# A change to a kernel

A Trainium2 kernel in Tile. Each change is traced through the code before it is run; then its result is given, and at the end why.

## The inputs

From the reference program:

~~~python
D_MODEL = 2048
BATCH = 1
SEQ = 256
DEPTH = 1
D_MLSTM = D_MODEL // 2
N_MLSTM_HEADS = 4
DV_HEAD = D_MLSTM // N_MLSTM_HEADS
DQK_HEAD = DV_HEAD // 2
D_QK = N_MLSTM_HEADS * DQK_HEAD
MLSTM_CHUNK = 128
CONV_WIDTH = 4
D_GMLP = D_MODEL - D_MLSTM
N_GMLP_GROUPS = 8
GMLP_GROUP = D_GMLP // N_GMLP_GROUPS
SPATIAL_CHUNK = 128
D_FF = 5632
N_SUBLAYERS = 3
N_MOD = 3
EPS = 1e-6
D_IN = 2 * D_QK + 2 * D_MLSTM + 2 * N_MLSTM_HEADS + 2 * D_GMLP
SPLITS = tuple(np.cumsum([D_QK, D_QK, D_MLSTM, D_MLSTM, N_MLSTM_HEADS, N_MLSTM_HEADS, D_GMLP])[:].tolist())
kernel_name = "hymba_style_mlstm_gmlp_macaron_adaln"
_first_inputs = setup_inputs
_narrow_inputs = setup_inputs
~~~

The reference program's inputs, by name, type and shape:

~~~text
x: float32 [1, 256, 2048]
c: float32 [1, 2048]
w_ada: float32 [1, 2048, 18432]
b_ada: float32 [1, 18432]
g_pre: float32 [1, 3, 2048]
g_post: float32 [1, 3, 2048]
w_ff_gate: float32 [1, 2, 2048, 5632]
w_ff_up: float32 [1, 2, 2048, 5632]
w_ff_down: float32 [1, 2, 5632, 2048]
w_in: float32 [1, 2048, 5128]
conv_w: float32 [1, 4, 1024]
conv_b: float32 [1, 1024]
b_igate: float32 [1, 4]
b_fgate: float32 [1, 4]
g_mhnorm: float32 [1, 4, 256]
gmlp_ln_g: float32 [1, 1024]
gmlp_ln_b: float32 [1, 1024]
w_spatial: float32 [1, 8, 128, 128]
b_spatial: float32 [1, 8, 128]
w_out: float32 [1, 2048, 2048]
~~~

## The kernel

This version passes the check below.

~~~python
from contextlib import ExitStack
import concourse.bass as bass
import concourse.tile as tile
from concourse import mybir
from concourse.masks import make_identity
from concourse._compat import with_exitstack
F32 = mybir.dt.float32
F32R = mybir.dt.float32r
AF = mybir.ActivationFunctionType
ALU = mybir.AluOpType
AX = mybir.AxisListType
P = 128
D = 2048
S = 256
NT = S // P
NK = D // P
FF = 5632
FB = 512
NBLK = FF // FB
EPS = 1e-6
H = 4
DV = 256
DM = 1024
BIG = 1.0e30
Q0, K0, V0, O0, G0, U0, GV0 = 0, 512, 1024, 2048, 3072, 3080, 4104
@with_exitstack
def tile_layer(
    ctx: ExitStack,
    tc: tile.TileContext,
    x, c, w_ada, b_ada, g_pre, g_post, w_ff_gate, w_ff_up, w_ff_down, w_in,
    conv_w, conv_b, b_igate, b_fgate, g_mhnorm, gmlp_ln_g, gmlp_ln_b,
    w_spatial, b_spatial, w_out, out,
):
    nc = tc.nc
    x, out, c = x[0], out[0], c[0]
    w_ada, b_ada, g_pre, g_post = w_ada[0], b_ada[0], g_pre[0], g_post[0]
    w_ff_gate, w_ff_up, w_ff_down = w_ff_gate[0], w_ff_up[0], w_ff_down[0]
    w_in, w_out, conv_w, conv_b = w_in[0], w_out[0], conv_w[0], conv_b[0]
    b_igate, b_fgate, g_mhnorm = b_igate[0], b_fgate[0], g_mhnorm[0]
    gmlp_ln_g, gmlp_ln_b = gmlp_ln_g[0], gmlp_ln_b[0]
    w_spatial, b_spatial = w_spatial[0], b_spatial[0]
    cpool = ctx.enter_context(tc.tile_pool(name="cpool", bufs=1))
    rawp = ctx.enter_context(tc.tile_pool(name="rawp", bufs=5))
    wsp = ctx.enter_context(tc.tile_pool(name="wsp", bufs=3))
    big = ctx.enter_context(tc.tile_pool(name="big", bufs=1))
    tp = ctx.enter_context(tc.tile_pool(name="tp", bufs=6))
    adap = ctx.enter_context(tc.tile_pool(name="adap", bufs=2))
    sm = ctx.enter_context(tc.tile_pool(name="sm", bufs=2))
    psp = ctx.enter_context(tc.tile_pool(name="psp", bufs=8, space=bass.MemoryType.PSUM))
    uid = [0]
    def nm(s):
        uid[0] += 1
        return f"{s}_{uid[0]}"
    def ps():
        return psp.tile([P, 512], F32, tag="ps", name=nm("ps"))
    def t2(shape=(P, 512), dtype=F32):
        return tp.tile(list(shape), dtype, tag="t2", name=nm("t2"))
    def small(shape, tag):
        return sm.tile(list(shape), F32, tag=tag, name=nm(tag))
    free_slots = list(range(9))
    class Half:
        def __init__(self, t):
            self.t = xt[:, t, :]
        def free(self):
            pass
    class Slot:
        def __init__(self, shape, dtype=F32):
            self.i = free_slots.pop(0)
            self.t = big.tile(list(shape), dtype, tag=f"s{self.i}", name=nm("big"))
        def free(self):
            free_slots.append(self.i)
    ident = cpool.tile([P, P], F32, name="ident")
    make_identity(nc, ident)
    ones = cpool.tile([P, P], F32, name="ones")
    nc.gpsimd.memset(ones, 1.0)
    nhalf = cpool.tile([P, 8], F32, name="nhalf")
    nc.gpsimd.memset(nhalf, -0.5)
    xt = cpool.tile([P, NT, D], F32, name="xt")
    v2r, v1r = t2((64, P)), t2((P, P))
    nc.sync.dma_start(xt[:, 0, :], x[0:P, :])
    nc.sync.dma_start(v2r[0:16], c.rearrange("(k p) -> k p", p=P))
    nc.sync.dma_start(xt[:, 1, :], x[P:2 * P, :])
    nc.sync.dma_start(v2r[16:64], g_pre.rearrange("j (k p) -> (j k) p", p=P))
    nc.sync.dma_start(v1r, b_ada[0:P * P].rearrange("(k p) -> k p", p=P))
    v1 = cpool.tile([P, P], F32, name="v1")
    v2 = cpool.tile([P, 64], F32, name="v2")
    v3 = cpool.tile([P, 48], F32, name="v3")
    cs = cpool.tile([P, NK], F32, name="cs")
    pt = ps()
    nc.tensor.transpose(pt[:, 0:64], v2r, ident[0:64, 0:64])
    nc.scalar.activation(cs, pt[:, 0:16], AF.Silu)
    nc.vector.tensor_copy(v2, pt[:, 0:64])
    pt = ps()
    nc.tensor.transpose(pt[:, 0:P], v1r, ident)
    nc.vector.tensor_copy(v1, pt[:, 0:P])
    hh = cpool.tile([P, NK, S], F32R, name="hh")
    hl = cpool.tile([P, NK, S], F32R, name="hl")
    am = cpool.tile([P, 3, NK], F32, name="am")
    bm = cpool.tile([P, 3, NK], F32, name="bm")
    gg = [None]
    last_split = [None]
    def behind(ins, other):
        if other is not None:
            tc.add_manual_dep(ins.ins, other.ins.name, mybir.DependencyInfo(
                mybir.DependencyClass.NoSync, mybir.DependencyReason.DATA), reason="order")
    def ada_sums(runs, n):
        acc = adap.tile([P, 2, 512], F32, tag="acc", name=nm("acc"))
        nk = 1024 // n
        for k0 in range(0, NK, nk):
            raw = rawp.tile([P, nk, 2, n], F32, tag="raw", name=nm("raw"))
            if runs[1] == runs[0] + n:
                nc.sync.dma_start(
                    raw.rearrange("p k r n -> p k (r n)"),
                    w_ada[k0 * P:(k0 + nk) * P, runs[0]:runs[0] + 2 * n].rearrange("(k p) n -> p k n", p=P))
            else:
                for r in range(2):
                    nc.sync.dma_start(
                        raw[:, :, r, :], w_ada[k0 * P:(k0 + nk) * P, runs[r]:runs[r] + n].rearrange(
                            "(k p) n -> p k n", p=P))
            yield acc
            first = last_split[0]
            for j in range(nk):
                k = k0 + j
                for r in range(2):
                    a = acc[:, r, 0:n]
                    if k == 0:
                        ins = nc.vector.tensor_scalar(a, raw[:, j, r, :], cs[:, 0:1], None, op0=ALU.mult)
                    else:
                        ins = nc.vector.scalar_tensor_tensor(
                            a, raw[:, j, r, :], cs[:, k:k + 1], a, op0=ALU.mult, op1=ALU.add)
                    behind(ins, first)
                    first = None
    def ada_cols(a, r, c0, n):
        sub, kind = r // 3, r % 3
        m0, m = c0 // P, n // P
        pa = ps()
        for i in range(m):
            nc.tensor.transpose(pa[:, i * P:(i + 1) * P], a[:, i * P:(i + 1) * P], ident)
        bias = v1[:, r * NK + m0:r * NK + m0 + m]
        dst = (bm if kind == 0 else am)[:, sub, m0:m0 + m]
        nc.vector.tensor_reduce(out=dst, in_=pa[:, 0:n].rearrange("p (m k) -> p m k", k=P), axis=AX.X, op=ALU.add)
        if kind == 0:
            nc.vector.tensor_tensor(out=dst, in0=dst, in1=bias, op=ALU.add)
        else:
            nc.vector.scalar_tensor_tensor(dst, dst, 1.0, bias, op0=ALU.add, op1=ALU.add)
            gp = v2[:, 16 + sub * NK + m0:16 + sub * NK + m0 + m]
            nc.vector.tensor_tensor(out=dst, in0=dst, in1=gp, op=ALU.mult)
    def ada_row(a, sub, c0):
        if gg[0] is None:
            gg[0] = Slot((P, D))
        br = t2((1, 512))
        nc.sync.dma_start(br, b_ada[(3 * sub + 2) * D + c0:(3 * sub + 2) * D + c0 + 512].unsqueeze(0))
        gpb = t2()
        nc.sync.dma_start(gpb, g_post[sub, c0:c0 + 512].partition_broadcast(P))
        nc.vector.tensor_tensor(out=a[0:1, :], in0=a[0:1, :], in1=br, op=ALU.add)
        yield
        pa = ps()
        nc.tensor.matmul(pa, ones, a, start=True, stop=True)
        nc.vector.scalar_tensor_tensor(
            gg[0].t[:, c0:c0 + 512], pa, 0.5 if sub != 1 else 1.0, gpb, op0=ALU.mult, op1=ALU.mult)
        yield
    def ada_unit(r, half):
        c0 = half * 1024
        for acc in ada_sums((r * D + c0, r * D + c0 + 512), 512):
            yield
        for i in range(2):
            if r % 3 == 2:
                pending.append(ada_row(acc[:, i, :], r // 3, c0 + i * 512))
            else:
                later(ada_cols, acc[:, i, :], r, c0 + i * 512, 512)
    class Side:
        def __init__(self, units, n_main):
            self.gens = [ada_unit(r, half) for r, half in units]
            self.rate = 8.0 * len(units) / max(1, n_main)
            self.credit = 0.0
        def step(self):
            self.credit += self.rate
            while self.credit >= 1.0 and self.gens:
                self.credit -= 1.0
                self._one()
        def _one(self):
            while self.gens:
                try:
                    next(self.gens[0])
                    return
                except StopIteration:
                    self.gens.pop(0)
        def drain(self):
            while self.gens:
                self._one()
            flush()
    side = [None]
    pending = []
    def later(fn, *args):
        def one():
            fn(*args)
            yield
        pending.append(one())
    def pump():
        while pending:
            g = pending.pop(0)
            try:
                next(g)
            except StopIteration:
                continue
            pending.insert(0, g)
            return
    def flush():
        while pending:
            pump()
    FULL = [(0, 4, 0), (4, 4, 4), (8, 4, 8), (12, 4, 12)]
    def load_w(src, k0, nk, c0, w):
        raw = rawp.tile([P, 4, 512], F32, tag="raw", name=nm("raw"))
        nc.sync.dma_start(
            raw[:, 0:nk, 0:w], src[k0 * P:(k0 + nk) * P, c0:c0 + w].rearrange("(k p) n -> p k n", p=P))
        return raw
    def split_w(rawv, slot, w, after):
        if slot is None:
            wh = wsp.tile([P, 2, 512], F32R, tag="wh", name=nm("wh"))
            wl = wsp.tile([P, 2, 512], F32R, tag="wl", name=nm("wl"))
        else:
            wh, wl = slot.t[:, 0], slot.t[:, 1]
        wh, wl = wh[:, :, 0:w], wl[:, :, 0:w]
        nc.scalar.copy(wh, rawv)
        last_split[0] = nc.vector.tensor_tensor(out=wl, in0=rawv, in1=wh.bitcast(F32), op=ALU.subtract)
        behind(last_split[0], after)
        return wh, wl
    def w_tiles(src, segs, c0, slots=(), w=512, after=None):
        i = 0
        for k0, nk, at in segs:
            raw = load_w(src, at, nk, c0, w)
            for half in range(nk // 2):
                wh, wl = split_w(raw[:, 2 * half:2 * half + 2, 0:w], slots[i] if i < len(slots) else None, w,
                                 after if i > 1 else None)
                i += 1
                for j in range(2):
                    yield k0 + half * 2 + j, wh[:, j, :], wl[:, j, :]
                pump()
            if side[0] is not None:
                side[0].step()
    def mm3(o, lh, ll, rh, rl, start, stop):
        nc.tensor.matmul(o, lh, rh, start=start, stop=False, skip_group_check=True)
        nc.tensor.matmul(o, lh, rl, start=False, stop=False, skip_group_check=True)
        nc.tensor.matmul(o, ll, rh, start=False, stop=stop, skip_group_check=True)
    def hold(src, segs, c0, w=512, after=None):
        n = sum(nk for _, nk, _ in segs) // 2
        slots = [None] * min(n, 3) + [Slot((P, 2, 2, 512), F32R) for _ in range(n - 3)]
        return list(w_tiles(src, segs, c0, slots, w, after)), slots[3:]
    def proj_t(src, c0, segs=FULL, banks=None, first=0):
        banks = banks or [ps(), ps()]
        last = segs[-1][0] + segs[-1][1] - 1
        for k, wh, wl in w_tiles(src, segs, c0):
            for m in range(4):
                o = banks[m // 2][:, (m % 2) * S:(m % 2 + 1) * S]
                mm3(o, wh[:, m * P:(m + 1) * P], wl[:, m * P:(m + 1) * P],
                    hh[:, k, :], hl[:, k, :], k == first and m % 2 == 0, k == last)
        return banks
    def tok_mm(k, wh, wl, t, bank):
        mm3(bank, hh[:, k, t * P:(t + 1) * P], hl[:, k, t * P:(t + 1) * P], wh, wl, k == 0, k == NK - 1)
    def proj_tok(src, c0, begun=None, w=512):
        banks, done = begun or ([ps(), ps()], 0)
        for k, wh, wl in w_tiles(src, FULL[done:], c0, w=w):
            for t in range(NT):
                tok_mm(k, wh, wl, t, banks[t][:, 0:w])
        return banks
    def split_act(dh, dl, src):
        nc.scalar.copy(dh, src)
        return nc.vector.tensor_tensor(out=dl, in0=src, in1=dh.bitcast(F32), op=ALU.subtract)
    def rstd_of(parts, n, width):
        ssum = small((P, 1), "ssum")
        if width > 1:
            nc.vector.tensor_reduce(out=ssum, in_=parts, axis=AX.X, op=ALU.add)
            src = ssum
        else:
            src = parts
        me = small((P, 1), "me")
        nc.vector.tensor_scalar(me, src, 1.0 / n, EPS, op0=ALU.mult, op1=ALU.add)
        r = small((P, 1), "rstd")
        nc.gpsimd.tensor_tensor(out=r, in0=me, in1=nhalf[:, 0:1], op=ALU.pow)
        return r
    def sumsq(dst, src):
        junk = t2()
        nc.scalar.activation(junk, src, AF.Square, accum_out=dst)
    def modulate(sub, k0, nk, src, n0, n1, act):
        w = n1 - n0
        hp = t2()[:, 0:nk * w].rearrange("p (k s) -> p k s", s=w)
        for j in range(nk):
            a, b = am[:, sub, k0 + j:k0 + j + 1], bm[:, sub, k0 + j:k0 + j + 1]
            sv = src[:, j * w:(j + 1) * w]
            if act:
                nc.scalar.activation(hp[:, j, :], sv, AF.Identity, bias=b, scale=a)
            else:
                nc.vector.tensor_scalar(hp[:, j, :], sv, a, b, op0=ALU.mult, op1=ALU.add)
        return split_act(hh[:, k0:k0 + nk, n0:n1], hl[:, k0:k0 + nk, n0:n1], hp)
    def x_sumsq(t):
        xp = small((P, 4), "xp")
        for q in range(4):
            sumsq(xp[:, q:q + 1], xt[:, t, q * 512:(q + 1) * 512])
        return rstd_of(xp, D, 4)
    def normed(t, q, r):
        n = t2()
        nc.vector.tensor_scalar(n, xt[:, t, q * 512:(q + 1) * 512], r, None, op0=ALU.mult)
        return n
    def to_h(sub, t, q, n, between=None):
        pn = ps()
        for j in range(4):
            nc.tensor.transpose(pn[:, j * P:(j + 1) * P], n[:, j * P:(j + 1) * P], ident)
        for i in range(0, 4, 2):
            ins = modulate(sub, q * 4 + i, 2, pn[:, i * P:], t * P, (t + 1) * P, q % 2 == 1)
            if between:
                between()
                between = None
        return ins
    def pre_norm_q(sub, q, rs, act=False):
        modulate_q(sub, q, transposed_q(q, rs), act)
    def transposed_q(q, rs):
        ns = [normed(t, q, rs[t]) for t in range(NT)]
        pns = []
        for k2 in range(2):
            pn = ps()
            for j in range(2):
                for t in range(NT):
                    nc.tensor.transpose(
                        pn[:, j * S + t * P:j * S + (t + 1) * P],
                        ns[t][:, (k2 * 2 + j) * P:(k2 * 2 + j + 1) * P], ident)
            pns.append(pn)
        return pns
    def modulate_q(sub, q, pns, act):
        for k2 in range(2):
            modulate(sub, q * 4 + k2 * 2, 2, pns[k2], 0, S, act or k2 == 1)
    def post_norm_t(y, yp, t, z3, last, xin):
        r = rstd_of(yp[t], D, 4)
        xp = small((P, 4), "xp")
        for q in range(4):
            c0 = q * 512
            nc.vector.scalar_tensor_tensor(
                xt[:, t, c0:c0 + 512], z3 if q == 3 else y[t].t[:, c0:c0 + 512], r, xin[t].t[:, c0:c0 + 512],
                op0=ALU.mult, op1=ALU.add)
            if last:
                nc.sync.dma_start(out[t * P:(t + 1) * P, c0:c0 + 512], xt[:, t, c0:c0 + 512])
            else:
                sumsq(xp[:, q:q + 1], xt[:, t, c0:c0 + 512])
        return None if last else rstd_of(xp, D, 4)
    def times_gg(y, t, q, src=None):
        ys = y[t].t[:, q * 512:(q + 1) * 512]
        z = t2() if q == 3 else ys
        nc.vector.tensor_tensor(out=z, in0=ys if src is None else src, in1=gg[0].t[:, q * 512:(q + 1) * 512], op=ALU.mult)
        return z
    def boundary(last_mm, evac, times_g, xin, y, yp, free, nxt, src=None, c0=None, w=512):
        last_mm(0)
        evac(0)
        z0 = times_g(0)
        if nxt is None:
            post_norm_t(y, yp, 0, z0, True, xin)
            last_mm(1)
            evac(1)
            z1 = times_g(1)
            post_norm_t(y, yp, 1, z1, True, xin)
            return None
        r0 = post_norm_t(y, yp, 0, z0, False, xin)
        n0 = [normed(0, q, r0) for q in range(2)]
        last_mm(1)
        for s_ in free:
            s_.free()
        banks = [ps(), ps()]
        evac(1)
        z1 = []
        ins = to_h(nxt, 0, 0, n0[0], lambda: z1.append(times_g(1)))
        kept, slots = hold(src, FULL[:2], c0, w=w, after=ins)
        to_h(nxt, 0, 1, n0[1])
        for k, wh, wl in kept:
            tok_mm(k, wh, wl, 0, banks[0][:, 0:w])
        r1 = post_norm_t(y, yp, 1, z1[0], False, xin)
        n1 = [normed(1, q, r1) for q in range(2)]
        to_h(nxt, 1, 0, n1[0])
        to_h(nxt, 1, 1, n1[1])
        for k, wh, wl in kept[:4]:
            tok_mm(k, wh, wl, 1, banks[1][:, 0:w])
        pre_norm_q(nxt, 2, (r0, r1))
        for k, wh, wl in kept[4:]:
            tok_mm(k, wh, wl, 1, banks[1][:, 0:w])
        pre_norm_q(nxt, 3, (r0, r1))
        for s_ in slots + y + xin + gg:
            s_.free()
        gg[0] = None
        return banks, 2
    def swiglu_evac(g, gb, ub):
        for i in range(2):
            sg, gt = t2(), t2()
            nc.scalar.activation(sg, gb[i], AF.Silu)
            nc.vector.tensor_tensor(out=gt, in0=sg, in1=ub[i], op=ALU.mult)
            split_act(g.t[:, 0, 2 * i:2 * i + 2, :], g.t[:, 1, 2 * i:2 * i + 2, :],
                      gt.rearrange("p (k s) -> p k s", s=S))
            yield
    def swiglu_sum(gb, ub, part):
        pv = part.t.rearrange("p k s -> p (k s)")
        gts = []
        for i in range(2):
            sg, gt = t2(), t2()
            nc.vector.tensor_tensor(out=sg, in0=pv[:, i * 512:(i + 1) * 512], in1=gb[i], op=ALU.add)
            nc.scalar.activation(sg, sg, AF.Silu)
            nc.vector.tensor_tensor(out=gt, in0=pv[:, 1024 + i * 512:1024 + (i + 1) * 512], in1=ub[i], op=ALU.add)
            nc.vector.tensor_tensor(out=gt, in0=sg, in1=gt, op=ALU.mult)
            gts.append(gt)
        part.free()
        g = Slot((P, 2, 4, S), F32R)
        for i in range(2):
            split_act(g.t[:, 0, 2 * i:2 * i + 2, :], g.t[:, 1, 2 * i:2 * i + 2, :],
                      gts[i].rearrange("p (k s) -> p k s", s=S))
        return g
    def swiglu_tok(g, gb, ub):
        gts = []
        for t in range(NT):
            sg, gt = t2(), t2()
            nc.scalar.activation(sg, gb[t], AF.Silu)
            nc.vector.tensor_tensor(out=gt, in0=sg, in1=ub[t], op=ALU.mult)
            gts.append(gt)
        yield
        for i in range(2):
            pg = ps()
            for j in range(2):
                for t in range(NT):
                    m = 2 * i + j
                    nc.tensor.transpose(pg[:, j * S + t * P:j * S + (t + 1) * P], gts[t][:, m * P:(m + 1) * P], ident)
            split_act(g.t[:, 0, 2 * i:2 * i + 2, :], g.t[:, 1, 2 * i:2 * i + 2, :],
                      pg.rearrange("p (k s) -> p k s", s=S))
            yield
    def ffn(idx, supers, begun, xin, nxt, nxt_src=None, nxt_c0=None, nxt_w=512):
        y = None
        yp = [small((P, 4), f"yp{t}") for t in range(NT)]
        def evac_y(si, q, t, bank):
            ys = y[t].t[:, q * 512:(q + 1) * 512]
            if si == 0:
                nc.scalar.copy(ys, bank)
            else:
                nc.vector.tensor_tensor(out=ys, in0=ys, in1=bank, op=ALU.add)
            if si == len(supers) - 1:
                sumsq(yp[t][:, q:q + 1], ys)
        for si, blocks in enumerate(supers):
            gs = []
            n = len(blocks)
            for b, segs, part, banks in blocks:
                if si == 0 and begun is not None and not gs:
                    gb = proj_tok(w_ff_gate[idx], b * FB, begun)
                    ub = proj_tok(w_ff_up[idx], b * FB)
                elif part is not None:
                    gb = proj_t(w_ff_gate[idx], b * FB, segs, None, segs[0][0])
                    ub = proj_t(w_ff_up[idx], b * FB, segs, None, segs[0][0])
                    flush()
                    gs.append(swiglu_sum(gb, ub, part))
                    continue
                else:
                    gb = proj_t(w_ff_gate[idx], b * FB, segs, banks and banks[0])
                    ub = proj_t(w_ff_up[idx], b * FB, segs, banks and banks[1])
                flush()
                gs.append(Slot((P, 2, 4, S), F32R))
                ev = swiglu_tok if si == 0 and begun is not None and len(gs) == 1 else swiglu_evac
                pending.append(ev(gs[-1], gb, ub))
            if y is None:
                y = [Slot((P, D)) for _ in range(NT)] if xin[0].__class__ is Half else [Half(t) for t in range(NT)]
            rows = [(4 * i, 4, 4 * b[0]) for i, b in enumerate(blocks)]
            def mms(k, wh, wl, t):
                g = gs[k // 4].t
                mm3(banks[t], g[:, 0, k % 4, t * P:(t + 1) * P], g[:, 1, k % 4, t * P:(t + 1) * P],
                    wh, wl, k == 0, k == 4 * n - 1)
            for q in range(4):
                banks = [ps(), ps()]
                if si == len(supers) - 1 and q == 2:
                    for s_ in xin:
                        s_.t
                if si == len(supers) - 1 and q == 3:
                    flush()
                    if side[0] is not None:
                        side[0].drain()
                    kept, slots = hold(w_ff_down[idx], rows, q * 512)
                    def last_mm(t):
                        for k, wh, wl in kept:
                            mms(k, wh, wl, t)
                    return boundary(last_mm, lambda t: evac_y(si, q, t, banks[t]), lambda t: times_gg(y, t, q), xin, y, yp, slots + gs,
                                    nxt, nxt_src, nxt_c0, nxt_w)
                else:
                    for k, wh, wl in w_tiles(w_ff_down[idx], rows, q * 512):
                        for t in range(NT):
                            mms(k, wh, wl, t)
                    for t in range(NT):
                        later(evac_y, si, q, t, banks[t])
                        if si == len(supers) - 1:
                            later(times_gg, y, t, q)
            if si < len(supers) - 1:
                for g in gs:
                    g.free()
    gate_up = (w_ff_gate[0], w_ff_up[0])
    rs = [x_sumsq(t) for t in range(NT)]
    def ada_pair(c0, n):
        for acc in ada_sums((D + c0, c0), n):
            yield
        for i in range(2):
            ada_cols(acc[:, i, 0:n], 1 - i, c0, n)
    pns = transposed_q(0, rs)
    for _ in ada_pair(0, 512):
        pass
    modulate_q(0, 0, pns, True)
    def spill(part, u, banks):
        for i in range(2):
            nc.scalar.copy(part.t.rearrange("p k s -> p (k s)")[:, u * 1024 + i * 512:u * 1024 + (i + 1) * 512],
                           banks[i])
            yield
    class First:
        def __init__(self):
            self.credit = 0.0
            self.rate = 0.9
            self.q = 1
            self.gen = ada_pair(512, 512)
        def step(self):
            self.credit += self.rate
            while self.credit >= 1.0 and self.gen:
                self.credit -= 1.0
                self.one()
        def one(self):
            try:
                next(self.gen)
            except StopIteration:
                pre_norm_q(0, self.q, rs, True)
                self.q += 1
                self.gen = ada_pair(self.q * 512, 512) if self.q < 4 else None
                self.one() if self.gen else None
        def until(self, q):
            while self.q <= q:
                self.one()
    first = First()
    side[0] = first
    supers = [[], [], []]
    for bs, n in (((0, 1, 2, 3, 4), 1), ((5, 6, 7), 2)):
        first.until(n - 1)
        for b in bs:
            part = Slot((P, 8, S))
            supers[0 if n == 2 else 1 if b < 4 else 2].append((b, FULL[n:], part, None))
            for u in range(2):
                pending.append(spill(part, u, proj_t(gate_up[u], b * FB, FULL[:n])))
        first.rate = 0.8
    first.until(2)
    banks = [proj_t(gate_up[u], 8 * FB, FULL[:3]) for u in range(2)]
    supers[0].insert(0, (8, FULL[3:], None, banks))
    first.until(3)
    flush()
    supers[2] += [(b, FULL, None, None) for b in (9, 10)]
    side[0] = Side([(r, i) for r in (3, 4, 6) for i in range(2)] + [(7, 0), (2, 0), (2, 1)], 97)
    class Reload:
        def __init__(self, t):
            self.slot = None
            self.t_ = t
        @property
        def t(self):
            if self.slot is None:
                self.slot = Slot((P, D))
                nc.sync.dma_start(self.slot.t, x[self.t_ * P:(self.t_ + 1) * P, :])
            return self.slot.t
        def free(self):
            self.slot.free()
    xin = [Reload(t) for t in range(NT)]
    blocks = [(4718, 410), (4308, 410), (3896, 412), (3484, 412), (G0, 412)]
    begun = ffn(0, supers, None, xin, 1, w_in, *blocks[0])
    side[0] = None
    mix_side = Side([(5, 0), (5, 1), (7, 1)], 42)
    v3r = t2((48, P))
    nc.sync.dma_start(v3r[0:32], conv_w.rearrange("j (k p) -> (j k) p", p=P))
    nc.sync.dma_start(v3r[32:40], conv_b.rearrange("(k p) -> k p", p=P))
    nc.sync.dma_start(v3r[40:48], b_spatial)
    pt = ps()
    nc.tensor.transpose(pt[:, 0:48], v3r, ident[0:48, 0:48])
    nc.vector.tensor_copy(v3, pt[:, 0:48])
    lng = Slot((P, 2, DM))
    nc.sync.dma_start(lng.t[:, 0, :], gmlp_ln_g.partition_broadcast(P))
    nc.sync.dma_start(lng.t[:, 1, :], gmlp_ln_b.partition_broadcast(P))
    wst_s = Slot((P, 8, P))
    wst = wst_s.t
    wspr = Slot((P, 8, P))
    nc.sync.dma_start(wspr.t, w_spatial.rearrange("g t s -> t g s"))
    for i in range(2):
        pw = ps()
        for j in range(4):
            nc.tensor.transpose(pw[:, j * P:(j + 1) * P], wspr.t[:, i * 4 + j, :], ident)
        nc.scalar.copy(wst[:, i * 4:i * 4 + 4, :], pw.rearrange("p (g t) -> p g t", t=P))
    nc.gpsimd.affine_select(out=wst, in_=wst, pattern=[[0, 8], [1, P]], compare_op=ALU.is_ge,
                            fill=0.0, base=0, channel_multiplier=-1)
    wspr.free()
    gbias = cpool.tile([P, 8], F32, name="gbias")
    nc.sync.dma_start(gbias[:, 0:4], b_igate.partition_broadcast(P))
    nc.sync.dma_start(gbias[:, 4:8], b_fgate.partition_broadcast(P))
    gv = Slot((P, NT, DM))
    gu = Slot((P, NT, DM))
    gx = cpool.tile([P, NT, 8], F32, name="gx")
    def part_of(c0, w, lo, n):
        a, b = max(c0, lo), min(c0 + w, lo + n)
        return (a - c0, b - c0, a - lo, b - lo) if a < b else None
    def gated_norm(t):
        st = small((P, 2, 6), "bst")
        for i in range(2):
            nc.vector.bn_stats(out=st[:, i, :], in_=gv.t[:, t, i * 512:(i + 1) * 512])
        mv = small((P, 2), "bmv")
        nc.vector.bn_aggr(out=mv, in_=st)
        ve = small((P, 1), "bve")
        nc.vector.tensor_scalar(ve, mv[:, 1:2], EPS, None, op0=ALU.add)
        r = small((P, 1), "brs")
        nc.gpsimd.tensor_tensor(out=r, in0=ve, in1=nhalf[:, 0:1], op=ALU.pow)
        yield
        for i in range(2):
            gvs = gv.t[:, t, i * 512:(i + 1) * 512]
            nc.vector.tensor_scalar(gvs, gvs, mv[:, 0:1], r, op0=ALU.subtract, op1=ALU.mult)
            nc.vector.tensor_tensor(out=gvs, in0=gvs, in1=lng.t[:, 0, i * 512:(i + 1) * 512], op=ALU.mult)
            nc.vector.tensor_tensor(out=gvs, in0=gvs, in1=lng.t[:, 1, i * 512:(i + 1) * 512], op=ALU.add)
            yield
    for i, (c0, w) in enumerate(blocks):
        banks = proj_tok(w_in, c0, begun if i == 0 else None, w)
        side[0] = mix_side
        for t in range(NT):
            for lo, dst in ((GV0, gv), (U0, gu)):
                pt_ = part_of(c0, w, lo, DM)
                if pt_:
                    nc.scalar.activation(dst.t[:, t, pt_[2]:pt_[3]], banks[t][:, pt_[0]:pt_[1]], AF.Gelu_apprx_tanh)
            pt_ = part_of(c0, w, G0, 8)
            if pt_:
                nc.vector.tensor_tensor(out=gx[:, t, :], in0=banks[t][:, 0:8], in1=gbias, op=ALU.add)
        if i == 2:
            for t in range(NT):
                pending.append(gated_norm(t))
    flush()
    lng.free()
    ea = cpool.tile([P, NT, 4], F32, name="ea")
    lf = cpool.tile([P, NT, 4], F32, name="lf")
    ai = cpool.tile([P, NT, 4], F32, name="ai")
    a0b = cpool.tile([P, 4], F32, name="a0b")
    mprev = cpool.tile([P, 4], F32, name="mprev")
    em = cpool.tile([P, 8], F32, name="em")
    pp_s = Slot((P, 13, P))
    pp = pp_s.t[:, 0:12, :].rearrange("p (h a) l -> p h a l", a=3)
    umask = pp_s.t[:, 12, :]
    nc.gpsimd.affine_select(out=umask, in_=ones, pattern=[[1, P]], compare_op=ALU.is_ge,
                            fill=0.0, base=0, channel_multiplier=-1)
    def gates():
        nc.vector.scalar_tensor_tensor(ea, gx[:, :, 4:8], -1.0, gx[:, :, 4:8], op0=ALU.mult, op1=ALU.max)
        nc.scalar.activation(ea, ea, AF.Exp, scale=-1.0)
        nc.scalar.activation(ea, ea, AF.Ln, bias=1.0)
        nc.vector.tensor_scalar(lf, gx[:, :, 4:8], 0.0, None, op0=ALU.min)
        nc.vector.tensor_tensor(out=lf, in0=lf, in1=ea, op=ALU.subtract)
        yield
        dus = []
        for t in range(NT):
            du = t2()
            nc.vector.tensor_tensor(
                out=du.rearrange("p (h l) -> p h l", l=P), in0=umask.unsqueeze(1).to_broadcast([P, 4, P]),
                in1=lf[:, t, :].unsqueeze(2).to_broadcast([P, 4, P]), op=ALU.mult)
            dus.append(du)
        yield
        pb = ps()
        nc.tensor.matmul(pb[:, 0:8], umask, lf.rearrange("p t h -> p (t h)"), start=True, stop=True)
        nc.vector.tensor_tensor(out=ai, in0=gx[:, :, 0:4], in1=pb[:, 0:8].rearrange("p (t h) -> p t h", h=4),
                                op=ALU.subtract)
        dis = []
        for t in range(NT):
            di = t2()
            nc.vector.tensor_tensor(
                out=di.rearrange("p (h l) -> p h l", l=P), in0=ident.unsqueeze(1).to_broadcast([P, 4, P]),
                in1=ai[:, t, :].unsqueeze(2).to_broadcast([P, 4, P]), op=ALU.mult)
            dis.append(di)
        yield
        for t in range(NT):
            pbr, par = ps(), ps()
            nc.tensor.matmul(pbr, ones, dus[t], start=True, stop=True)
            nc.tensor.matmul(par, ones, dis[t], start=True, stop=True)
            ar, br, mr = t2(), t2(), t2()
            nc.scalar.copy(ar, par)
            nc.scalar.copy(br, pbr)
            yield
            for h in range(H):
                sl = slice(h * P, (h + 1) * P)
                nc.vector.tensor_tensor_scan(mr[:, sl], ar[:, sl], ar[:, sl],
                                             0.0 if t == 0 else mprev[:, h:h + 1], op0=ALU.max, op1=ALU.max)
            br3 = br.rearrange("p (h l) -> p h l", l=P)
            mr3 = mr.rearrange("p (h l) -> p h l", l=P)
            mm_ = t2()
            nc.gpsimd.affine_select(out=mm_.rearrange("p (h l) -> p h l", l=P), in_=mr3,
                                    pattern=[[0, 4], [1, P]], compare_op=ALU.is_ge, fill=BIG,
                                    base=0, channel_multiplier=-1)
            if t == 0:
                nc.vector.tensor_tensor(out=mprev, in0=br3[:, :, P - 1], in1=mr3[:, :, P - 1], op=ALU.add)
                nc.vector.tensor_tensor(out=a0b, in0=ai[:, 0, :], in1=br3[:, :, P - 1], op=ALU.add)
            mt = t2()
            nc.vector.tensor_tensor(out=mt, in0=mr, in1=br, op=ALU.add)
            for h in range(H):
                sl = slice(h * P, (h + 1) * P)
                nc.scalar.activation(pp[:, h, 2 * t, :], mm_[:, sl], AF.Exp, bias=ai[:, t, h:h + 1], scale=-1.0)
                if t == 1:
                    nc.scalar.activation(pp[:, h, 1, :], mr[:, sl], AF.Exp, bias=a0b[:, h:h + 1], scale=-1.0)
            yield
            pe = ps()
            for h in range(H):
                nc.tensor.transpose(pe[:, h * P:(h + 1) * P], mt[:, h * P:(h + 1) * P], ident)
            nc.scalar.activation(em[:, t * 4:t * 4 + 4], pe.rearrange("p (h l) -> p h l", l=P)[:, :, 0], AF.Exp,
                                 scale=-1.0)
            yield
    cat = [None] * 4
    def to_cat(src, base, k2):
        pc = ps()
        for j in range(2):
            k = k2 * 2 + j
            for t in range(NT):
                nc.tensor.transpose(pc[:, j * S + t * P:j * S + (t + 1) * P], src.t[:, t, k * P:(k + 1) * P], ident)
        split_act(cat[base].t[:, k2 * 2:k2 * 2 + 2, :], cat[base + 1].t[:, k2 * 2:k2 * 2 + 2, :],
                  pc.rearrange("p (k s) -> p k s", s=S))
    def spatial():
        for i in range(2):
            for t in range(NT):
                pz = ps()
                for j in range(4):
                    g = i * 4 + j
                    nc.tensor.matmul(pz[:, j * P:(j + 1) * P], wst[:, g, :], gv.t[:, t, g * P:(g + 1) * P],
                                     start=True, stop=True)
                for j in range(4):
                    g = i * 4 + j
                    us = gu.t[:, t, g * P:(g + 1) * P]
                    nc.vector.scalar_tensor_tensor(us, pz[:, j * P:(j + 1) * P], v3[:, 40 + g:41 + g], us,
                                                   op0=ALU.add, op1=ALU.mult)
                yield
        gv.free()
        wst_s.free()
        cat[2], cat[3] = Slot((P, 8, S), F32R), Slot((P, 8, S), F32R)
        for k2 in range(4):
            to_cat(gu, 2, k2)
            yield
        gu.free()
    qk = Slot((P, 8, S))
    def conv(i, banks):
        for m in range(4):
            ch = i * 4 + m
            srcp = banks[m // 2][:, (m % 2) * S:(m % 2 + 1) * S]
            dst = qk.t[:, ch, :]
            nc.vector.tensor_scalar(dst, srcp, v3[:, 24 + ch:25 + ch], v3[:, 32 + ch:33 + ch],
                                    op0=ALU.mult, op1=ALU.add)
            for j in (2, 1, 0):
                sh = 3 - j
                nc.vector.scalar_tensor_tensor(
                    dst[:, sh:S], srcp[:, 0:S - sh], v3[:, j * 8 + ch:j * 8 + ch + 1], dst[:, sh:S],
                    op0=ALU.mult, op1=ALU.add)
            nc.scalar.activation(dst, dst, AF.Silu)
            if m % 2:
                yield
    pending.append(gates())
    pending.append(spatial())
    for i in range(2):
        banks = proj_t(w_in, i * 512)
        pending.insert(0, conv(i, banks))
    vv = Slot((P, NT, DM))
    def v_half(i):
        banks = proj_tok(w_in, V0 + i * 512)
        for t in range(NT):
            nc.scalar.copy(vv.t[:, t, i * 512:(i + 1) * 512], banks[t])
    v_half(0)
    flush()
    sps = []
    def scores():
        for h in range(H):
            pS = ps()
            nc.tensor.matmul(pS[:, 0:S], qk.t[:, 4 + h, 0:P], qk.t[:, h, :], start=True, stop=True)
            nc.tensor.matmul(pS[:, S:S + P], qk.t[:, 4 + h, P:S], qk.t[:, h, P:S], start=True, stop=True)
            sp = t2((P, 384))
            nc.vector.scalar_tensor_tensor(
                sp, pS[:, 0:384], float(P) ** -0.5, pp[:, h, :, :].rearrange("p a l -> p (a l)"),
                op0=ALU.mult, op1=ALU.mult)
            sps.append(sp)
            yield
    pending.append(scores())
    v_half(1)
    flush()
    qk.free()
    pp_s.free()
    so = Slot((P, NT, DM))
    gmb = Slot((P, DM))
    nc.sync.dma_start(gmb.t, g_mhnorm.rearrange("h e -> (h e)").partition_broadcast(P))
    num = Slot((P, NT, DM))
    nsq = cpool.tile([P, NT, 4], F32, name="nsq")
    rec = cpool.tile([P, 8], F32, name="rec")
    qv = cpool.tile([P, 8], F32, name="qv")
    fac = cpool.tile([P, 8], F32, name="fac")
    def values():
        pd = ps()
        for h in range(H):
            sp = sps[h]
            hs = slice(h * DV, (h + 1) * DV)
            pn = ps()
            nc.tensor.matmul(pn[:, 0:DV], sp[:, 0:P], vv.t[:, 0, hs], start=True, stop=True)
            nc.tensor.matmul(pn[:, DV:2 * DV], sp[:, P:2 * P], vv.t[:, 0, hs], start=True, stop=False)
            nc.tensor.matmul(pn[:, DV:2 * DV], sp[:, 2 * P:3 * P], vv.t[:, 1, hs], start=False, stop=True)
            nc.tensor.matmul(pd[:, h:h + 1], sp[:, 0:P], ones[:, 0:1], start=True, stop=True)
            nc.tensor.matmul(pd[:, 4 + h:5 + h], sp[:, P:2 * P], ones[:, 0:1], start=True, stop=False)
            nc.tensor.matmul(pd[:, 4 + h:5 + h], sp[:, 2 * P:3 * P], ones[:, 0:1], start=False, stop=True)
            for t in range(NT):
                nc.scalar.copy(num.t[:, t, hs], pn[:, t * DV:(t + 1) * DV])
                junk = t2((P, DV))
                nc.scalar.activation(junk, num.t[:, t, hs], AF.Square, accum_out=nsq[:, t, h:h + 1])
            yield
        nc.vector.tensor_copy(rec, pd[:, 0:8])
        nc.vector.scalar_tensor_tensor(rec, rec, -1.0, rec, op0=ALU.mult, op1=ALU.max)
        nc.vector.tensor_tensor(out=rec, in0=rec, in1=em, op=ALU.max)
        nc.vector.reciprocal(out=rec, in_=rec)
        nc.vector.tensor_tensor(out=qv, in0=nsq.rearrange("p t h -> p (t h)"), in1=rec, op=ALU.mult)
        nc.vector.tensor_tensor(out=qv, in0=qv, in1=rec, op=ALU.mult)
        nc.vector.tensor_scalar(qv, qv, 1.0 / DV, EPS, op0=ALU.mult, op1=ALU.add)
        nc.gpsimd.tensor_tensor(out=qv, in0=qv, in1=nhalf, op=ALU.pow)
        nc.vector.tensor_tensor(out=fac, in0=qv, in1=rec, op=ALU.mult)
        yield
    pending.append(values())
    for i in range(2):
        banks = proj_tok(w_in, O0 + i * 512)
        for t in range(NT):
            ss = so.t[:, t, i * 512:(i + 1) * 512]
            nc.scalar.activation(ss, banks[t], AF.Sigmoid)
            nc.vector.tensor_tensor(out=ss, in0=ss, in1=gmb.t[:, i * 512:(i + 1) * 512], op=ALU.mult)
    flush()
    vv.free()
    gmb.free()
    cat[0], cat[1] = Slot((P, 8, S), F32R), Slot((P, 8, S), F32R)
    def heads():
        for h in range(H):
            hs = slice(h * DV, (h + 1) * DV)
            for t in range(NT):
                nc.vector.scalar_tensor_tensor(so.t[:, t, hs], num.t[:, t, hs], fac[:, t * 4 + h:t * 4 + h + 1],
                                               so.t[:, t, hs], op0=ALU.mult, op1=ALU.mult)
            if h:
                to_cat(so, 0, h - 1)
                yield
        to_cat(so, 0, H - 1)
        yield
    yp = [small((P, 4), f"yp{t}") for t in range(NT)]
    y = None
    def wo_mm(k, wh, wl, t, bank):
        ch, cl = cat[2 * (k // 8)].t, cat[2 * (k // 8) + 1].t
        mm3(bank, ch[:, k % 8, t * P:(t + 1) * P], cl[:, k % 8, t * P:(t + 1) * P], wh, wl, k == 8, k == 7)
    def wo_half(q, half, banks):
        for k, wh, wl in w_tiles(w_out, FULL[2:] if half == 0 else FULL[:2], q * 512):
            for t in range(NT):
                wo_mm(k, wh, wl, t, banks[t])
    def wo_evac(q, t, bank):
        sumsq(yp[t][:, q:q + 1], bank)
    pending.append(heads())
    b0 = [ps(), ps()]
    wo_half(0, 0, b0)
    flush()
    num.free()
    so.free()
    y = [Slot((P, D)) for _ in range(NT)]
    for q in range(4):
        banks = b0 if q == 0 else [ps(), ps()]
        if q:
            wo_half(q, 0, banks)
        if q < 3:
            wo_half(q, 1, banks)
            for t in range(NT):
                later(wo_evac, q, t, banks[t])
                later(times_gg, y, t, q, banks[t])
        else:
            flush()
            side[0].drain()
            kept, slots = hold(w_out, FULL[:2], q * 512)
            def last_mm(t):
                for k, wh, wl in kept:
                    wo_mm(k, wh, wl, t, banks[t])
            side[0] = None
            begun = boundary(last_mm, lambda t: wo_evac(q, t, banks[t]),
                             lambda t: times_gg(y, t, q, banks[t]), [Half(t) for t in range(NT)], y, yp, slots + cat,
                             2, w_ff_gate[1], 0)
    side[0] = Side([(8, i) for i in range(2)], 100)
    whole = [(b, FULL, None, None) for b in range(NBLK)]
    ffn(1, [whole[0:4], whole[4:8], whole[8:11]], begun, [Half(t) for t in range(NT)], None)
_INS = ["x", "c", "w_ada", "b_ada", "g_pre", "g_post", "w_ff_gate", "w_ff_up", "w_ff_down", "w_in",
        "conv_w", "conv_b", "b_igate", "b_fgate", "g_mhnorm", "gmlp_ln_g", "gmlp_ln_b",
        "w_spatial", "b_spatial", "w_out"]
_OUTS = [((1, 256, 2048), "float32")]
def kernel(**inputs):
    import numpy as _np
    import concourse.bacc as _bacc
    import concourse.tile as _tile
    from concourse import mybir as _mybir
    from concourse.bass_utils import run_bass_kernel_spmd as _run
    nc = _bacc.Bacc("TRN2", target_bir_lowering=False, num_devices=1)
    arrays, args = {}, []
    for name in _INS:
        a = _np.ascontiguousarray(inputs[name])
        arrays[f"in_{name}_dram"] = a
        args.append(nc.dram_tensor(f"in_{name}_dram", a.shape, _mybir.dt.from_np(a.dtype), kind="ExternalInput").ap())
    for i, (shape, dtype) in enumerate(_OUTS):
        dt = _mybir.dt.from_np(_np.dtype(dtype))
        args.append(nc.dram_tensor(f"out_{i}_dram", shape, dt, kind="ExternalOutput").ap())
    with _tile.TileContext(nc) as tc:
        tile_layer(tc, *args)
    r = _run(nc, [arrays], core_ids=[0])
    return r.results[0]["out_0_dram"]
~~~

## The check

Each version is built for the chip and then run in the instruction-level simulator with its race detector on. The run must end, and the outputs must be finite and agree with the reference within bounds. A version can fail by a data race, a semaphore race, a deadlock, NaN or inf, wrong values, a read of memory that it has not written, or a refusal by the build. The simulator fills memory that was never written with NaN and refuses most reads of bytes that still belong to an earlier tile. Tile gives a tile its slot at its first write; tiles of one tag take their slots in the order in which the code first writes them, while other ready work may be reordered; a deadlock over slots is found when the kernel is built.

## Change 1, to the kernel above

~~~diff
--- before.py
+++ after.py
@@ -544,7 +544,7 @@
     first.until(3)
     flush()
     supers[2] += [(b, FULL, None, None) for b in (9, 10)]
-    side[0] = Side([(r, i) for r in (3, 4, 6) for i in range(2)] + [(7, 0), (2, 0), (2, 1)], 97)
+    side[0] = Side([(r, i) for r in (3, 4, 6) for i in range(2)] + [(7, 0), (2, 0), (2, 1)], 100)
     class Reload:
         def __init__(self, t):
             self.slot = None
~~~

### Trace

1. The diff has one hunk. The second argument of the `Side(...)` built before `ffn(0, ...)` goes from 97 to 100, so `self.rate = 8.0 * len(units) / max(1, n_main)` goes from 72/97 = 0.7423 to 72/100 = 0.72. No shape, tag, bank or index is edited. What moves is the point in the traced program where each `ada_unit` advances, and so where its `ada_row` or `ada_cols` work enters `pending`. The buffers behind that include `acc`, `am`, `bm` and `gg[0]`.

2. Credits per unit. `ada_unit` calls `ada_sums` with n = 512, so `nk = 1024 // n` = 2 and `range(0, NK, nk)` gives 8 yields. A ninth `next` runs the last chunk's sums, appends to `pending`, then raises StopIteration. `_one` pops that generator and takes the next unit's first yield in the same call. Unit u (from 0) therefore ends in call 8(u+1)+1. The units are (3,0), (3,1), (4,0), (4,1), (6,0), (6,1), (7,0), (2,0), (2,1). Unit 7, (2,0), ends in call 65, and unit 8, (2,1), ends in call 73.

3. Steps available. `w_tiles` calls `side[0].step()` once per segment.
 Super 0 holds block 8 with `FULL[3:]` (1 segment, gate and up: 2) and blocks 5, 6, 7 with `FULL[2:]` (4 each: 12). Its down projection has 4 rows times 4 q: 16. Sum 30.
 Super 1 holds blocks 0 to 3 with `FULL[1:]` (6 each: 24) and 16 for down. Sum 40, cumulative 70.
 Super 2 holds block 4 (6) and blocks 9 and 10 with `FULL` (8 each), which is 22, cumulative 92. Down has 3 rows: q=0 ends at 95, q=1 at 98, q=2 at 101.
 At q=3, `hold` comes after the drain, so 101 steps precede the drain.

4. First trip and middle trip at the new rate. Step 1 leaves credit 0.72 and makes no call. Step 2 reaches 1.44 and makes call 1. Call 65 needs 65/0.72 = 90.3, so step 91. There (2,0) appends `ada_row` for c0 = 0 and 512. Block 10's `flush()` after step 92 runs both, which creates `gg[0]` and writes columns 0:1024.

5. Is `gg` ready for q=0 and q=1? `later(times_gg, y, t, q)` is queued after steps 95 and 98 and reads columns 0:512 and 512:1024. Both were written by the flush after step 92, so these reads close.

6. Does taking `gg`'s slot later (step 91 instead of 88) exhaust `free_slots`? Super 2 holds 3 gate slots, `gg` makes 4, the two `Reload` slots make 6, and `hold` with n = 6 takes 3 more, giving 9 of `range(9)`. The total is the same in either timing and fits.

7. Is `gg` ready for q=2? Columns 1024:1536 come only from the `ada_row` that (2,1) appends in call 73. At the old rate call 73 needs 73*97/72 = 98.35, so step 99, inside q=2. The append then precedes `later(times_gg, y, t, 2)`, and `pending`, a FIFO here, keeps the order. At the new rate it needs 73/0.72 = 101.4, so step 102. After step 101 the total is 72.72, which is 72 calls. The margin is 0.28 of a credit, so float rounding does not decide it. Unit 8 has not ended.

8. What happens at q=3. The code runs `flush()` first and `side[0].drain()` second. The flush executes `times_gg(y, t, 2)` for t = 0 and 1, with `in1=gg[0].t[:, q * 512:(q + 1) * 512]`, columns 1024:1536. Only the later `drain()` makes call 73, appends the (2,1) rows and flushes them, which writes 1024:2048. In traced order the read precedes the only write. Tile's dependency tracking then treats that write as following the read, so it does not repair the order.

9. What those bytes hold. `gg[0]` is a `[P, 2048]` tile in a `big` slot tag. All nine slots held parts or gate tiles in earlier supers (8 KiB per partition each), so columns 1024:1536 still carry an earlier tile's bytes. The simulator refuses that read.

10. Remaining places: `ada_cols` of (3..4, 6, 7) end by call 57, well before use. q=3's `times_gg` runs in `boundary` after the drain, so it closes.

11. Weighing: one fault, fixed by trace-time counting and independent of scheduling. The q=2 multiplication reads `gg` columns that this tile has not yet written. The forecast is a refused read of another tile's data, ahead of any NaN or wrong output.

Verdict before the run: it reads memory that it has not written, or goes out of bounds (chance of passing: 3 in 100).

### Result

The version read memory that it had not written, or went out of bounds.

~~~text
RuntimeError: Attempt to read data for sbuf tensor big_927_7500 (id: 820) accessed memory that's potentially conflicting with
  - big_72_503 (line 69, id: 75)
~~~

## Trying a fix

Steps 7 to 9 found this fault. The refused read of `big_927_7500` is likely the q=2 `times_gg` on `gg[0]`; `big_72_503`, from line 69, is likely the slot's earlier tile. The (2,1) rows must enter `pending` before `later(times_gg, y, t, 2)`; swapping `flush()` and `drain()` comes too late.

~~~diff
--- before.py
+++ after.py
@@ -483,4 +483,6 @@
                         for t in range(NT):
                             mms(k, wh, wl, t)
+                    if si == len(supers) - 1 and q == 2 and side[0] is not None:
+                        side[0].drain()
                     for t in range(NT):
                         later(evac_y, si, q, t, banks[t])
~~~

After step 101 the added drain makes call 73 and flushes both (2,1) rows, so columns 1024:2048 are written before either q=2 `times_gg` is queued. The two open q=2 banks and two row banks fit the eight PSUM slots, and `big` still peaks at nine. The second `ffn` has no unit left by then, since call 17 comes at step 107 of 118 before its last down projection. The remaining risk is a hidden second fault. Chance of passing: 93 in 100.

The patched version passed the check.

The run confirms that the order is cured in the simulator; the patched version was not run on a chip. It keeps the 100; call 73 and both (2,1) rows now come after the q=2 products in the trace, ahead of that quarter's evacuation. The `w_out` loop also flushes before it drains at q=3. There (5,1) ends in call 17 at step 30, long before use, so only its count protects it.

## Why change 1 failed

The deciding rule is in the code: in `ffn`, `pending` is served as a FIFO, and `times_gg` may only follow the `ada_row` that fills its `gg` columns. Before the change, the constant 97 alone kept that order; the flush-then-drain at q=3 never did.

A chip would meet the fault too: by the code, the product takes the slot's old bytes and `y` columns 1024:1536 are wrong. Not run on a chip.

The trace in hindsight. The forecast was right, by the real cause. Steps 7 and 8 decided it, and the recount of 30, 70, 92 and 101 holds.

Step 4 is false in "Block 10's `flush()` after step 92 runs both, which creates `gg[0]`". The rows are appended at step 91. The two `pump()` calls in the next segment already run the first `ada_row` to its second yield, creating `gg[0]` and writing columns 0:512; the flush runs only the second row. Step 5 repeats it in "Both were written by the flush after step 92". The columns are still written before use, so its conclusion stands. Step 6 likewise gives the steps of the append, 91 and 88, as those at which the slot is taken; the first `pump()` of the next segment takes it. Its total of nine stands.

The names in the message fit. Counting the calls of `nm` gives 72 to the `part` of block 2, which holds slot 2. Following `free_slots` as a queue, `gg[0]` is the next tile to take slot 2.

To carry over. When a change alters the pacing rate of interleaved background work, count the calls up to the point where each consumer is queued and check that the last producer has been queued before it, since a later drain does not help a read already issued.
